# A change to a kernel

A Trainium2 kernel in raw Bass. Each change is traced through the code before it is run; then its result is given, and at the end why.

## The inputs

From the reference program:

~~~python
D_MODEL = 1024
BATCH = 1
SEQ = 2048
DEPTH = 1
RW_HEADS = 8
RW_HEAD_DIM = 64
RW_WIDTH = RW_HEADS * RW_HEAD_DIM
DECAY_LORA = 64
AAA_LORA = 64
GATE_LORA = 128
GN_EPS = 64e-5
NSA_HEADS = 8
NSA_KV_HEADS = 2
NSA_HEAD_DIM = 64
NSA_WIDTH = NSA_HEADS * NSA_HEAD_DIM
NSA_KV_WIDTH = NSA_KV_HEADS * NSA_HEAD_DIM
CMP_BLOCK = 32
CMP_STRIDE = 16
SEL_BLOCK = 64
N_SELECT = 8
WINDOW = 512
Q_BLOCK = 128
N_NSA_BRANCH = 3
FORCE_SCORE = 1e6
NEG_INF = -1e30
N_GROUPS = 4
EXPERTS_PER_GROUP = 8
N_EXPERTS = N_GROUPS * EXPERTS_PER_GROUP
TOP_K = 2
D_EXPERT = 512
ROW_BLOCK = 128
PLE_DIM = 256
NORM_EPS = 1e-6
RW_SIZES = (RW_WIDTH, RW_WIDTH, RW_WIDTH, DECAY_LORA, AAA_LORA, GATE_LORA)
REST_SIZES = (NSA_WIDTH, NSA_KV_WIDTH, NSA_KV_WIDTH, NSA_KV_WIDTH, NSA_KV_WIDTH,
              NSA_KV_WIDTH, NSA_KV_WIDTH, N_NSA_BRANCH * NSA_HEADS, D_MODEL, D_MODEL)
RW_IN = 3 * RW_WIDTH + DECAY_LORA + AAA_LORA + GATE_LORA
kernel_name = 'hybrid_rwkv7_nsa_hiermoe_block'
~~~

The reference program's inputs, by name, type and shape:

~~~text
x: float32 [1, 2048, 1024]
p: float32 [1, 1, 2048, 256]
g_mix: float32 [1, 1024]
w_in: float32 [1, 1024, 5144]
mu_shift: float32 [1, 1792]
rw_w0: float32 [1, 512]
rw_w2: float32 [1, 64, 512]
rw_a0: float32 [1, 512]
rw_a2: float32 [1, 64, 512]
rw_g2: float32 [1, 128, 512]
rw_k_k: float32 [1, 512]
rw_k_a: float32 [1, 512]
rw_r_k: float32 [1, 8, 64]
rw_ln_w: float32 [1, 512]
rw_ln_b: float32 [1, 512]
cmp_pos_k: float32 [1, 32, 64]
cmp_pos_v: float32 [1, 32, 64]
cmp_k_w1: float32 [1, 2048, 64]
cmp_k_w2: float32 [1, 64, 64]
cmp_v_w1: float32 [1, 2048, 64]
cmp_v_w2: float32 [1, 64, 64]
nsa_gate_b: float32 [1, 24]
w_up_rwkv: float32 [1, 512, 1024]
w_up_nsa: float32 [1, 512, 1024]
w_out: float32 [1, 1024, 1024]
g_ffn: float32 [1, 1024]
w_group: float32 [1, 1024, 4]
b_group: float32 [1, 4]
w_router: float32 [1, 1024, 32]
b_router: float32 [1, 32]
w_exp_gate_up: float32 [1, 32, 1024, 1024]
w_exp_down: float32 [1, 32, 512, 1024]
w_ple_proj: float32 [1, 256, 1024]
g_ple_norm: float32 [1, 1024]
g_ple_gate_in: float32 [1, 1024]
w_ple_gate: float32 [1, 1024, 1024]
g_final: float32 [1024]
~~~

## The kernel

This version passes the check below. Parts that the changes do not touch are left out, as marked.

~~~python
from contextlib import ExitStack
import math
import numpy as np
import concourse.bass as bass
from concourse import mybir
F32 = mybir.dt.float32
F32R = mybir.dt.float32r
I32 = mybir.dt.int32
ALU = mybir.AluOpType
ACT = mybir.ActivationFunctionType
AX = mybir.AxisListType
P = 128
D = 1024
S = 2048
DC = D // P
NT = S // P
# ... lines 17 to 23 left out
NSA_HEADS, KV_HEADS = 8, 2
Q_PER_KV = NSA_HEADS // KV_HEADS
# ... lines 26 to 53 left out
        self.before, self.per = self.n, per
# ... lines 55 to 58 left out
class Stage:
    def __init__(self, nc, ctx, name):
        self.nc, self.ctx, self.name, self.numbers = nc, ctx, name, []
    def sb(self, name, shape, dt=F32):
        return self.ctx.enter_context(self.nc.sbuf_tensor(f"{self.name}_{name}", shape, dt))
    def ps(self, name, shape, dt=F32):
# ... lines 65 to 69 left out
    def lasting_sem(self, name, whole):
        return whole.enter_context(self.nc.semaphore(f"{self.name}_{name}"))
# ... lines 72 to 109 left out
QCH = QT // CH
N_RW = RW_IN // P
N_COLS = Z_ROWS // P + 1
# ... lines 113 to 116 left out
class Fill:
    def __init__(self):
# ... lines 119 to 126 left out
        self.at = {job: n for n, job in enumerate(self.jobs)}
# ... lines 128 to 130 left out
        self.first, steps = [], 0
        for kind, _, _ in self.jobs:
# ... lines 133 to 140 left out
        at = self.first[lead]
        for _ in range(PREP_SLOTS):
# ... lines 143 to 145 left out
        for upto, goal in ((SLOTS * (QCH - 1) - 4, self.first[self.at[("cols", 1, N_RW)]]),
# ... lines 147 to 149 left out
            n, begin, done = upto - done, at, upto
            for s in range(n):
                end = begin + (goal - begin) * (s + 1) // n
# ... lines 153 to 155 left out
        for q in range(1, NQ):
            last = self.first[self.at[("cols", q - 1, N_COLS - 1)]]
# ... lines 158 to 163 left out
def stage_front(nc, A, Z, x_t, early):
    H = RW_HEADS
    F = Fill()
# ... lines 167 to 170 left out
    with ExitStack() as ctx:
# ... lines 172 to 207 left out
        ident = st.sb("ident", [P, P])
# ... lines 209 to 226 left out
        turned, scored, w_made, u_made, s_made, o_made = (
            st.sem(n) for n in ("turned", "scored", "w_made", "u_made", "s_made", "o_made"))
# ... lines 229 to 236 left out
        block = st.block()
        W = A["w_in"][0].rearrange("(c p) n -> p c n", p=P)
        flat = lambda t: t.rearrange("p h t -> p (h t)")
# ... lines 240 to 242 left out
        half = lambda i: slice(i * B64, (i + 1) * B64)
        by32 = lambda t: t.rearrange("p (h n) -> p h n", n=B32)
        by64 = lambda t: t.rearrange("p (h n) -> p h n", n=B64)
        def width(j):
            return N_GATE if j == GATE_TILE else P
# ... lines 248 to 263 left out
        def _(sync):
# ... lines 265 to 279 left out
            def load_z(c):
                last = F.tile_no[F.at[("cols", c // QCH, N_RW - 1)]]
# ... lines 282 to 321 left out
            def diagonal_back(c):
                sync.wait_ge(blk_w, 64 * (c + 1))
                for r in range(2):
                    own = slice(r * B16, (r + 1) * B16)
                    sync.dma_start(blk[quad(r), :, :], Z["diag"].rearrange("q h i n -> (q h) i n")[:, own, own]).then_inc(blk_in, 16)
            def inverses_out(c):
                sync.wait_ge(y16_ok, c + 1)
                sync.wait_ge(d16_in, 64 * c)
                for r in range(2):
                    own = slice(r * B16, (r + 1) * B16)
# ... lines 332 to 347 left out
            for c in range(NCH):
                if c == NCH - 3:
                    sync.wait_ge(split_ok, DC * (NQ - 1))
                    for a, n in enumerate(("k", "v")):
                        for d in range(2):
                            own = slice(d * HD, (d + 1) * HD)
# ... lines 354 to 435 left out
        def _(pe):
# ... lines 437 to 482 left out
            def lora(c):
# ... lines 484 to 486 left out
                for i in range(PAIRS):
                    own = slice(i * P, (i + 1) * P)
# ... lines 489 to 541 left out
            def diagonal(c):
                pe.wait_ge(in_ok, c + 1)
                for i in range(PAIRS):
                    for s in range(2):
                        own = slice(s * HD, (s + 1) * HD)
# ... lines 547 to 551 left out
            def chunk(c):
# ... lines 553 to 563 left out
                for i in range(PAIRS):
                    if i:
                        pe.wait_ge(m_ok, 8 * c + 2 * i)
                    for n, src in enumerate((bt, kt)):
                        for s in range(2):
                            own = slice(s * HD, (s + 1) * HD)
# ... lines 570 to 692 left out
        def _(act):
# ... lines 694 to 814 left out
            def chunk(c):
# ... lines 816 to 843 left out
                act.copy(C64[quad(1), :, 0:B32], by32(eb[quad(1), 1, 0:H * B32])).then_inc(c2_ok, 1)
# ... lines 845 to 849 left out
                act.copy(X3[half(1), :, :], by64(xb[half(1), 1, :])).then_inc(x3_ok, 1)
                slot()
                act.wait_ge(w_made, c + 1)
                act.copy(flat(Wt[:, :, :]), cb[:, 1, :]).then_inc(wt_ok, 1)
# ... lines 854 to 861 left out
                act.copy(flat(o[:, k, :, :]), xb[:, 0, :]).then_inc(o_ok, 1)
# ... lines 863 to 872 left out
        def _(dve):
            v = Chain(dve, vec)
            wide = lambda t, n: t.rearrange("p (i o) -> p i o", o=1).to_broadcast([t.shape[0], t.shape[1], n])
            per = lambda n: wide(par[:, n, :], CH)
            def low(m):
                if m >= n_tiles:
                    return
                dve.wait_ge(wh_ok, m + 1)
                cols_ = width(F.jobs[tile_at[m]][2])
                dve.tensor_tensor(w_r[:, m % 2, :, 0:cols_].bitcast(F32R), w_raw[:, m % 2, :, 0:cols_], w_h[:, m % 2, :, 0:cols_],
                                  ALU.subtract).then_inc(wr_ok, 1)
# ... lines 884 to 892 left out
            def ended(n, kind, q, j):
                if kind == "turn":
# ... lines 895 to 897 left out
                    own = slice(t * P, (t + 1) * P)
                    dve.wait_ge(turn_h, m + 1)
                    dve.tensor_tensor(hT_r[:, 4 * h:4 * h + 4, own].bitcast(F32R), by4(fb[:, n % 2, :]), hT_h[:, 4 * h:4 * h + 4, own],
                                      ALU.subtract).then_inc(turn_out, 1)
# ... lines 902 to 910 left out
            def split(q, c):
                dve.wait_ge(split_h, DC * (q - 1) + c + 1)
                dve.tensor_tensor(hT_r[:, c, :].rearrange("p (a t) -> p a t", a=QCH).bitcast(F32R), x_t[:, :, c * P:(c + 1) * P],
                                  hT_h[:, c, :].rearrange("p (a t) -> p a t", a=QCH), ALU.subtract).then_inc(split_ok, 1)
# ... lines 915 to 927 left out
            def center(c):
                dve.wait_ge(mean_made, c + 1)
                dve.tensor_tensor(flat(o[:, c % 2, :, :]), flat(o[:, c % 2, :, :]), cb[:, 0, :], ALU.subtract).then_inc(cen_ok, 1)
# ... lines 931 to 1045 left out
            def chunk(c):
# ... lines 1047 to 1051 left out
                for s in range(2):
                    own = slice(s * HD, (s + 1) * HD)
# ... lines 1054 to 1077 left out
                dve.transpose(flat(D2[:, 1, :, :]), flat(D2[:, 0, :, :])).then_inc(d1_ok, 1)
# ... lines 1079 to 1102 left out
                dve.tensor_copy(invT[half(0), :, half(1)], by64(eb[half(0), 1, :])).then_inc(inv_ok, 1)
# ... lines 1104 to 1112 left out
                dve.tensor_copy(flat(U[:, :, :]), cb[:, 0, :]).then_inc(u_ok, 1)
# ... lines 1114 to 1120 left out
                for s in range(2):
                    own = slice(s * HD, (s + 1) * HD)
                    v.mark(dve.tensor_tensor(state[own, :, :], mid[own, :, own],
                                             eb[own, 0, 0:PAIRS * HD].rearrange("p (i d) -> p i d", i=PAIRS), ALU.add))
                v.wait()
                dve.tensor_tensor(state[:, :, :], state[:, :, :], wide(dec[:, k, 1, :], HD), ALU.mult).then_inc(s_ok, 1)
# ... lines 1127 to 1139 left out
            scale_keys(NCH + 1, NCH - 1)
            affine(NCH - 1)
            add_bonus(NCH - 1)
            gated(NCH - 1)
CMP_BLOCK, CMP_STRIDE, SEL_BLOCK, N_SELECT, WINDOW = 32, 16, 64, 8, 512
N_CMP = (S - CMP_BLOCK) // CMP_STRIDE + 1
N_SEL = S // SEL_BLOCK
HIGHEST = 3e38
WIN, SEL = 0, 1
RUN = 1024
class Plan:
# ... lines 1151 to 1157 stand in the diff
                self.units.append((*pairs[n + ahead], WIN))
            self.units.append((t, g, SEL))
        self.at = {unit: u for u, unit in enumerate(self.units)}
# ... lines 1161 to 1168 stand in the diff
        self.small = self.at[WINDOW // P + 1, KV_HEADS - 1, SEL] + 1
# ... lines 1170 to 1186 stand in the diff
        later = self.n + 2 * self.FRONTS_APART
        for n in reversed(range(len(pairs))):
            t, g = pairs[n]
# ... lines 1190 to 1196 stand in the diff
        for n, (t, g) in enumerate(pairs):
            out = self.out_step[n]
            marks += [(out - 10, 0, n, "scores", t, g), (out - 4, 1, n, "turn", t, g), (out, 2, n, "out", t, g)]
            marks += [(out - 9, 0.3, n, "exps", t, g), (out - 7, 0.6, n, "inverse", t, g), (out + 3, 2.5, n, "select", t, g)]
            pool += [(out - 6, 0, n, "normalise", t, g), (out - 3, 0.5, n, "add_heads", t, g), (out, 2, n, "open", t, g),
                     (out + 4, 0.7, n, "choose", t, g), (max(self.begin[self.at[t, g, SEL]] - 2, out + 4), 1, n, "bias", t, g)]
            if g == 0 and t + 2 < NT:
                pool.append((self.last[self.at[t + 2, 1, SEL]] + 1, 2, n, "take_q", t, 0))
# ... lines 1205 to 1211 stand in the diff
        self.pool = [what[3:] for what in sorted(pool)]
        self.misc = {}
        for step, _, _, kind, t, k in sorted(marks):
            if kind == "exps":
                put(self.act, step, kind, t, k)
                continue
            if kind in ("inverse", "select", "totals"):
                put(self.dve, step, kind, t, k)
                continue
            self.misc[kind, t, k] = len(self.misc)
            put(self.pe, step, kind, t, k)
            put(self.dve if kind == "scores" else self.act, step, kind, t, k)
        self.tail = 6
        for t, g in pairs:
# ... lines 1226 to 1231 stand in the diff
        t, _, b = self.units[u]
        return max(0, t - WINDOW // P) if b == WIN else 0
    def width(self, u):
        return (self.units[u][0] + 1 - self.low(u)) * P
    def home(self, u):
# ... lines 1237 to 1251 stand in the diff
        for v in range(u):
            start = self.home(v)[1]
            if self.units[v][2] == SEL and max(column, start) < min(column + self.width(u), start + self.width(v)):
# ... lines 1255 to 1261 stand in the diff
            return -1, 0
        if u >= self.small + 2:
            return f[u - 2], f[u - 1]
# ... lines 1265 to 1276 stand in the diff
def stage_nsa(nc, A, Z, shared, early):
    G, R = KV_HEADS, Q_PER_KV
    outer = ExitStack()
    with outer:
        kp = Stage(nc, outer, "at")
        k_hi, k_lo = (kp.sb(n, [P, 2, G, S]) for n in ("k_hi", "k_lo"))
        v2 = kp.sb("v2", [P, 2, NT, G, P])
        kcmp = kp.sb("kcmp", [P, P])
        vcmp = kp.sb("vcmp", [P, G, HD])
        gates = kp.sb("gates", [P, NT, N_GATE])
        ident = kp.sb("ident", [P, P])
        KINDS = ((ROW_KW, ROW_VW), (ROW_KS, ROW_VS))
        F = Plan()
# ... lines 1290 to 1296 left out
        qf = take(QF * R * P).rearrange("p (k h t) -> p k h t", k=QF, h=R)
# ... lines 1298 to 1300 left out
        q_raw = kp.sb("q_raw", [P, G, R, P])
        q_s = kp.sb("q_s", [P, 2, G, R, P])
        q_in, q_high, q_ok = (kp.lasting_sem(n, Z["whole"]) for n in ("q_in", "q_high", "q_ok"))
        qf_in = [kp.lasting_sem(f"qf_in{k}", Z["whole"]) for k in range(QF)]
        def q_rows(t, g):
            return Z["z"][ROW_Q + g * R * HD:ROW_Q + (g + 1) * R * HD, :].rearrange("(h d) s -> d h s", d=HD)[:, :, t * P:(t + 1) * P]
# ... lines 1307 to 1315 left out
        def split_q(pool, o):
# ... lines 1317 to 1319 left out
            every, rest = slice(0, P), slice(HD, P)
# ... lines 1321 to 1323 left out
            pool.tensor_tensor(whole(q_s, rest).bitcast(F32R), raw(rest), whole(q_s, rest), ALU.subtract).then_inc(q_ok, 1)
            pool.wait_ge(q_ok, o + 1)
        with ExitStack() as ctx:
# ... lines 1327 to 1344 left out
            tabs, in_g, in_w, id_ok, hid_made, pos_ok, hid_ok, out_made, out_ok, turned, v_high, v_ok, w2_clear = (
# ... lines 1346 to 1379 left out
            def _(pool):
# ... lines 1381 to 1400 left out
                for h in range(2):
                    half = slice(h * 64, h * 64 + 64)
# ... lines 1403 to 1416 left out
            def _(pe):
                def turn_v(n):
# ... lines 1419 to 1424 left out
                    ins.then_inc(turned, 1)
# ... lines 1426 to 1458 left out
            def _(act):
                def high(i):
                    br, g = i // G, i % G
                    act.wait_ge(in_k[i], 32)
                    act.copy(k_hi[:, br, g, :].bitcast(F32R), key_rows(i)).then_inc(k_high, 1)
# ... lines 1464 to 1469 left out
                for a in range(2):
                    act.copy(pos_p[:, a:a + 1], out[0:HD, POS + a:POS + a + 1]).then_inc(pos_ok, 1)
# ... lines 1472 to 1477 left out
                def values(n):
                    act.wait_ge(turned, n + 1)
# ... lines 1480 to 1495 left out
            def _(dve):
                def low(i):
                    br, g = i // G, i % G
                    dve.wait_ge(k_high, i + 1)
                    dve.tensor_tensor(k_lo[:, br, g, :].bitcast(F32R), key_rows(i), k_hi[:, br, g, :], ALU.subtract).then_inc(k_ok, 1)
                def value_rests(n):
                    dve.wait_ge(v_high, n + 1)
                    at = (slice(None), n // 4, slice(n % 4 * 4, n % 4 * 4 + 4), slice(None))
                    dve.tensor_tensor(v2[at + (slice(HD, P),)].bitcast(F32R), tp[:, n % 4, :].rearrange("p (t g d) -> p t g d", t=4, g=G),
                                      v2[at + (slice(0, HD),)], ALU.subtract).then_inc(v_ok, 1)
# ... lines 1506 to 1522 left out
        with ExitStack() as ctx:
# ... lines 1524 to 1532 left out
            UR = 8
            least, total = st.sb("least", [P, UR, 2, R]), st.sb("total", [P, UR, R])
            weight = st.sb("weight", [P, R])
            PT = 3
            p_hi, p_lo = st.sb("p_hi", [P, PT, R, P]), st.sb("p_lo", [P, PT, R, P])
            oT = st.sb("oT", [P, R, P])
            y, yT = st.sb("y", [P, Y, G, R, HD]), st.sb("yT", [P, NSA_W // P, P])
            s_bank, t_bank = st.ps("s_bank", [P, 2, RUN]), st.ps("t_bank", [P, 2, 512])
            o_bank, misc = st.ps("o_bank", [P, 512]), st.ps("misc", [P, 512])
            tabs = st.sem("tabs")
            s_made, s_read, exp_ok, turned, hi_ok, lo_ok, pv_made, ot_ok = (
                st.sem(n) for n in ("s_made", "s_read", "exp_ok", "turned", "hi_ok", "lo_ok", "pv_made", "ot_ok"))
# ... lines 1545 to 1558 left out
            flat = lambda a: a.rearrange("p h t -> p (h t)")
# ... lines 1560 to 1562 left out
            def sc_of(u):
                side, column = F.home(u)
                return (sc_even, sc_odd)[side][:, :, column:column + F.width(u)]
# ... lines 1566 to 1573 left out
            def _(pool):
# ... lines 1575 to 1582 left out
                def take_q(t):
                    pool.wait_ge(s_made, F.run_end[F.at[t + 2, G - 1, SEL]])
# ... lines 1585 to 1591 left out
                def add_heads(t, g):
# ... lines 1593 to 1596 left out
                    for h in range(2, R):
                        pool.wait_ge(added, (R - 1) * f + h - 1)
                        pool.tensor_tensor(total_p, total_p, pct[0:N_CMP, h, :], ALU.add).then_inc(added, 1)
                pv = Chain(pool, pool_vec)
                def open_y(t, g):
# ... lines 1602 to 1608 left out
                    own = y_of(t)[:, g, :, :]
                    if F.out_is_first(t, g):
                        pool.tensor_tensor(own, by_head(room_o), wide_heads(gate_of(t, g, 0)), ALU.mult).then_inc(opened, 1)
                    else:
                        pv.link(pool.tensor_tensor(by_head(room_o), by_head(room_o), wide_heads(gate_of(t, g, 0)), ALU.mult))
                        pool.tensor_tensor(own, own, by_head(room_o), ALU.add).then_inc(opened, 1)
# ... lines 1615 to 1621 left out
                def add(t, j):
                    g, b = j // 2, j % 2
                    u, own = F.at[t, g, b], y_of(t)[:, g, :, :]
# ... lines 1625 to 1627 left out
                    if b == WIN and not F.out_is_first(t, g):
                        pool.tensor_tensor(own, by_head(room_b), wide_heads(weight[:, :]), ALU.mult).then_inc(y_ok, 1)
                    else:
                        pv.link(pool.tensor_tensor(by_head(room_b), by_head(room_b), wide_heads(weight[:, :]), ALU.mult))
                        pool.tensor_tensor(own, own, by_head(room_b), ALU.add).then_inc(y_ok, 1)
                    pool.wait_ge(y_ok, u + 1)
                def bias(t, g):
                    f, keys = front_no(t, g), (t + 1) * P
                    blocks = keys // SEL_BLOCK
# ... lines 1637 to 1639 left out
                    if F.table_free(u):
                        pool.wait_ge(s_read, F.table_free(u))
                    pool.tensor_tensor(tg[:, column:column + keys].rearrange("p (n b) -> p n b", n=blocks),
                                       t_sel[:, S - t * P:S - t * P + keys].rearrange("p (n b) -> p n b", n=blocks),
                                       sel[:, f % SELS, 0:blocks].rearrange("p (n o) -> p n o", o=1).to_broadcast([P, blocks, SEL_BLOCK]),
# ... lines 1645 to 1664 left out
            def _(pe):
                def misc_free(n):
                    pe.wait_ge(misc_read, n)
                def event(kind, t, k):
                    n = F.misc[kind, t, k]
                    if kind == "scores":
                        own = slice(k * HD, (k + 1) * HD)
                        pe.wait_ge(qf_in[order(t) % QF], 32 * (order(t) // QF + 1))
                        misc_free(n)
                        for h in range(R):
                            ins = pe.matmul(misc[:, h * P:h * P + N_CMP], qf[own, order(t) % QF, h, :], kcmp[own, 0:N_CMP], start=True, stop=True)
                    if kind == "turn":
                        pe.wait_ge(pc_ok, front_no(t, k) + 1)
                        misc_free(n)
                        for h in range(R):
                            ins = pe.transpose(misc[0:N_CMP, h * P:(h + 1) * P], pc[:, h, 0:N_CMP], ident[:, :])
                    if kind == "out":
                        misc_free(n)
                        pe.wait_ge(added, (R - 1) * (front_no(t, k) + 1))
                        pe.matmul(misc[:, R * HD:R * HD + N_SEL], heads_sum[0:N_CMP, :], overlap[0:N_CMP, :], start=True, stop=True)
                        for h in range(R):
                            ins = pe.matmul(misc[:, h * HD:(h + 1) * HD], pct[0:N_CMP, h, :], vcmp[0:N_CMP, k, :], start=True, stop=True)
                    if kind == "back":
                        pe.wait_ge(ot_ok, F.at[t, k // 2, k % 2] + 1)
                        misc_free(n)
                        for h in range(R):
                            ins = pe.matmul(misc[:, h * HD:(h + 1) * HD], oT[:, h, :], pair[:, :], start=True, stop=True)
                    if kind == "turn_y":
                        pe.wait_ge(y_ok, F.at[t, G - 1, SEL] + 1)
                        misc_free(n)
                        for c in range(NSA_W // P):
                            ins = pe.transpose(misc[:, c * P:(c + 1) * P], y_of(t)[:, c // 2, 2 * (c % 2):2 * (c % 2) + 2, :]
# ... lines 1697 to 1710 stand in the diff
                    pe.wait_ge(q_ok, order(t) + 1)
                    if i >= 2:
                        pe.wait_ge(s_read, i - 1)
                    key = F.low(u) * P + at
                    for c in range(0, wide, 512):
                        size = min(512, wide - c)
                        dst = s_bank[:, i % 2, c:c + size]
                        for n, k in enumerate((k_hi, k_lo)):
                            ins = pe.matmul(dst, q_s[:, t % 2, g, h, :].bitcast(F32R),
# ... lines 1720 to 1734 stand in the diff
                        turn(n)
                    if 0 <= n - 2 < F.n:
                        weigh(n - 2)
                    for what in F.pe.get(n, ()):
                        event(*what)
                    for i, u, h, at, wide, last in F.runs_at.get(n, ()):
                        score(i, u, h, at, wide)
            @block.scalar
            def _(act):
                def event(kind, t, k):
                    f = front_no(t, k)
                    n = F.misc.get((kind, t, k))
                    if kind == "exps":
                        act.wait_ge(misc_read, F.misc["scores", t, k] + 1)
                        for h in range(R):
# ... lines 1750 to 1752 left out
                    if kind == "turn":
# ... lines 1754 to 1756 left out
                        act.copy(flat(pct[0:N_CMP, :, :]), misc[0:N_CMP, :]).then_inc(misc_read, 1)
                    if kind == "out":
                        act.wait_ge(misc_made, n + 1)
                        act.copy(room_o, misc[:, 0:R * HD + N_SEL]).then_inc(misc_read, 1)
                    if kind == "back":
                        act.wait_ge(misc_made, n + 1)
                        act.copy(room_b, misc[:, 0:R * HD]).then_inc(misc_read, 1)
                    if kind == "turn_y":
# ... lines 1765 to 1767 left out
                        act.copy(flat(yT[:, :, :]), misc[:, :]).then_inc(misc_read, 1)
# ... lines 1769 to 1771 left out
                def exp(i, u, h, at, wide):
                    act.wait_ge(s_read, i + 1)
                    sc, size = sc_of(u), at + wide
                    act.activation(sc[:, h, 0:size], sc[:, h, 0:size], ACT.Exp, scale=-1.0,
                                   bias=least[:, u % UR, 1 if at else 0, h:h + 1], accum_out=total[:, u % UR, h:h + 1]).then_inc(exp_ok, 1)
                def take_out(n, u):
                    act.wait_ge(pv_made, n - 1)
                    if u:
                        act.wait_ge(y_ok, u)
                    act.copy(flat(oT[:, :, :]), o_bank[:, :]).then_inc(ot_ok, 1)
                for n in STEPS:
                    ended = F.block[n - 2][0] if 0 <= n - 2 < F.n and n - 1 == F.first[F.block[n - 2][0] + 1] else None
# ... lines 1784 to 1800 stand in the diff
                    if ended is not None and not early:
                        take_out(n, ended)
                act.wait_ge(y_out, NT * 16)
            @block.vector
            def _(dve):
                v = Chain(dve, vec)
                def compressed_scores(n, t, g):
                    dve.wait_ge(misc_made, n + 1)
                    for h in range(R):
                        ins = dve.tensor_tensor_reduce(
                            out=pc[:, h, 0:N_CMP], in0=misc[:, h * P:h * P + N_CMP],
                            in1=t_cmp[:, P - t * (P // CMP_STRIDE):P - t * (P // CMP_STRIDE) + N_CMP],
                            scale=-SLOPES[g * R + h], scalar=HIGHEST, op0=ALU.add, op1=ALU.min, accum_out=cst[:, 0, h:h + 1])
# ... lines 1814 to 1825 left out
                def totals(t, j):
                    u = F.at[t, j // 2, j % 2]
                    dve.wait_ge(exp_ok, R * (u + 1))
                    dve.reciprocal(total[:, u % UR, :], total[:, u % UR, :]).then_inc(tot_ok, 1)
                def event(kind, t, k):
# ... lines 1831 to 1835 left out
                    if kind == "select":
                        select(t, k)
                    if kind == "totals":
                        totals(t, k)
                def mask(i, u, h, at, wide):
                    t, g, b = F.units[u]
                    dve.wait_ge(s_made, i + 1)
                    if b == SEL:
                        dve.wait_ge(tg_ok, front_no(t, g) + 1)
                        column = F.home(u)[1] + at
# ... lines 1846 to 1864 stand in the diff
                        mask(i, u, h, at, wide)
N_GROUPS, PER_GROUP = 4, 8
N_EXPERTS = N_GROUPS * PER_GROUP
D_EXPERT = 512
MAX_BLOCKS = 2 * S // P + N_EXPERTS
N_LOGITS = N_GROUPS + N_EXPERTS
FINAL = N_EXPERTS + 2
def stage_mix(nc, A, Z, keep):
    lg = keep["lg"]
    with ExitStack() as ctx:
        st = Stage(nc, ctx, "mx")
        YC = RW_W // P
        TW = 256
# ... lines 1878 to 1885 left out
        part = st.sb("part", [P, 2, TW])
# ... lines 1887 to 1890 left out
        ident, stat = st.sb("ident", [P, P]), st.sb("stat", [P, 2, 4])
# ... lines 1892 to 1900 left out
        squares, ms_ok, roots, xn_ok, turned, ht_ok, l_made, l_ok = (
            st.sem(n) for n in ("squares", "ms_ok", "roots", "xn_ok", "turned", "ht_ok", "l_made", "l_ok"))
        stored, h_out = st.sems("stored", TB), st.sem("h_out")
        block = st.block()
        tile = lambda b, t: b * TB + t
        column = lambda d: slice(d * P, (d + 1) * P)
# ... lines 1907 to 1909 left out
        def _(sync):
# ... lines 1911 to 1919 left out
            def load_gates(b, half):
                if b:
                    sync.wait_ge(ups_read, DC * (b - 1) + HALF * (half + 1))
                for n in range(2):
                    at = ROW_MERGE + n * D + half * HALF * P
                    sync.dma_start(mg[:, n, half * HALF:(half + 1) * HALF, :], Z["z"][at:at + HALF * P, b * TW:(b + 1) * TW]
                                   .rearrange("(c p) s -> p c s", p=P)).then_inc(mg_in[half], 16)
# ... lines 1927 to 1987 left out
        def _(pe):
# ... lines 1989 to 2000 left out
            def project(b, t):
                if b:
                    pe.wait_ge(out_ok, tile(b - 1, t) + 1)
                own = slice(t * P, (t + 1) * P)
                for n in range(2):
                    half = slice(n * 512, (n + 1) * 512)
# ... lines 2007 to 2014 left out
            def turn(m, half):
                pe.wait_ge(xn_ok, m + 1)
                pe.wait_ge(ht_ok, 2 * m + half)
                for c in range(HALF):
                    ins = pe.transpose(tp[:, c * P:(c + 1) * P], xn[:, (half * HALF + c) * P:(half * HALF + c + 1) * P], ident[:, :])
                ins.then_inc(turned, 1)
# ... lines 2021 to 2054 left out
        def _(act):
            def up_highs(d):
                act.wait_ge(w_in[d % RAW], 32 * (d // RAW + 1))
                act.copy(up_h[:, :, :, column(d)].bitcast(F32R), up_slot(d)).then_inc(up_high, 1)
            def wo_highs(c):
                act.wait_ge(w_in[c % RAW], 32 * (DC // RAW) + 16 * (c // RAW + 1))
                act.copy(wo_h[:, c, :].bitcast(F32R), slots[c % RAW]).then_inc(wo_high, 1)
# ... lines 2062 to 2064 left out
            def square(m):
                act.wait_ge(out_ok, m + 1)
                act.wait_ge(turned, 2 * m)
# ... lines 2068 to 2072 left out
            def take_turned(m, half):
                act.wait_ge(turned, 2 * m + half + 1)
                act.wait_ge(l_made, m)
                act.copy(hT[:, half * HALF:(half + 1) * HALF, :].rearrange("p c t -> p (c t)"), tp[:, :]).then_inc(ht_ok, 1)
# ... lines 2077 to 2105 left out
        def _(dve):
            v = Chain(dve, vec)
            def up_rests(d):
                dve.wait_ge(up_high, d + 1)
                dve.tensor_tensor(up[:, :, :, column(d)].bitcast(F32R), up_slot(d), up_h[:, :, :, column(d)],
                                  ALU.subtract).then_inc(up_ok, 1)
            def wo_rests(c):
                dve.wait_ge(wo_high, c + 1)
                dve.tensor_tensor(wo[:, c, :].bitcast(F32R), slots[c % RAW], wo_h[:, c, :], ALU.subtract).then_inc(wo_ok, 1)
# ... lines 2115 to 2122 left out
            def mix(b, d):
# ... lines 2124 to 2132 left out
                split(v, part[:, 0, :], mixed_h[:, d, :], mixed[:, d, :]).then_inc(mixed_ok, 1)
# ... lines 2134 to 2186 left out
def stage_route(nc, A, Z, keep, wx):
# ... lines 2188 to 2190 left out
    with ExitStack() as ctx:
# ... lines 2192 to 2194 left out
        gmax, gsum, g_at, m1, m2, at, ratio, total = (small(n) for n in ("gmax", "gsum", "g_at", "m1", "m2", "at", "ratio", "total"))
# ... lines 2196 to 2204 left out
        ident = wx["ident"]
# ... lines 2206 to 2209 left out
        CHUNK = NT // 4
# ... lines 2211 to 2213 left out
        block = st.block()
# ... lines 2215 to 2223 left out
        def _(pool):
# ... lines 2225 to 2239 left out
            half = slice(0, DC // 2)
# ... lines 2241 to 2244 left out
        def _(pe):
            pe.wait_ge(init, 6)
            pe.wait_ge(hots_ok, 1)
            flat = both[:, :, :].rearrange("p e t -> p (e t)")
# ... lines 2249 to 2258 left out
        def _(act):
# ... lines 2260 to 2264 left out
            for h in range(2):
                half = slice(h * DC // 2, (h + 1) * DC // 2)
                act.copy(gate_w[:, 0, half, :].bitcast(F32R), raw[:, 0, :].rearrange("p (c n) -> p c n", c=DC)[:, half, :]).then_inc(high_ok, 1)
        @block.vector
        def _(dve):
# ... lines 2270 to 2272 left out
            wide = lambda t, n: t.to_broadcast([P, NT, n])
# ... lines 2274 to 2281 left out
            groups = lg[:, :, 0:N_GROUPS]
# ... lines 2283 to 2314 left out
            flat = lambda t: t[:, :, :].rearrange("p e t -> p (e t)")
# ... lines 2316 to 2337 left out
            for n in range(2):
                for k in range(NT // CHUNK):
                    own = slice(k * CHUNK, (k + 1) * CHUNK)
# ... lines 2341 to 2358 left out
def stage_experts(nc, A, Z, keep, wx, last):
    ends = keep["ends"]
    with ExitStack() as ctx:
        st = Stage(nc, ctx, "ex")
        FC = D_EXPERT // P
        PART = DC * D_EXPERT
# ... lines 2365 to 2375 left out
        ident = wx["ident"]
        tp, gu, tph, yps = st.ps("tp", [P, 2, 512]), st.ps("gu", [P, 2, 512]), st.ps("tph", [P, 512]), st.ps("yps", [P, 2, 512])
        zeros_ok, z_out = st.sem("zeros_ok"), st.sem("z_out")
        idx_ok, x_in, turned, xh_ok, xt_ok, gate_made, up_made = (
# ... lines 2380 to 2382 left out
        block = st.block()
# ... lines 2384 to 2386 left out
        def part(p, k):
# ... lines 2388 to 2396 left out
        def blocks(eng, e, body):
# ... lines 2398 to 2405 left out
        def _(sync):
# ... lines 2407 to 2430 left out
            for p in (GATE, UP):
                sync.wait_ge(parts_ok, 3 * N_EXPERTS + p + 1)
                own = slice(p * DC // 2, (p + 1) * DC // 2)
# ... lines 2434 to 2505 left out
        def _(act):
            def high(i, k, p):
                act.wait_ge(raw_in[p], (2 * i + k + 1) * 16)
                for h in range(2):
                    half = slice(h * PART // 2, (h + 1) * PART // 2)
# ... lines 2511 to 2548 left out
        def _(dve):
            def rest(i, k, p):
                e = 2 * i + k
                for h in range(2):
                    half = slice(h * PART // 2, (h + 1) * PART // 2)
# ... lines 2554 to 2587 left out
def final_weights(last):
    flat = last["raw"][:, :, :].rearrange("p k n -> p (k n)")
    cut = lambda a, n: flat[:, a * D:(a + n) * D].rearrange("p (c n) -> p c n", n=D)
    return cut(0, DC), cut(DC, PLE // P), flat[:, (DC + 2) * D:(DC + 3) * D], flat[:, (DC + 3) * D:(DC + 4) * D]
def stage_moe(nc, A, Z):
    with ExitStack() as ctx:
# ... lines 2594 to 2597 left out
        with ExitStack() as kept:
            ks = Stage(nc, kept, "wk")
            raw, g_in = ks.sb("raw", [P, 3, DC * D_EXPERT]), ks.sb("g_in", [P, DC])
            last = dict(raw=raw, g_in=g_in, raw_in=[ks.lasting_sem(f"last_in{k}", Z["whole"]) for k in range(3)])
# ... lines 2602 to 2609 left out
def stage_final(nc, A, Z, keep, last):
    out_row, weight = keep["out_row"], keep["weight"]
    with ExitStack() as ctx:
# ... lines 2613 to 2628 left out
        total, mean, root, inv = (st.sb(n, [P, 2, 3]) for n in ("total", "mean", "root", "inv"))
        ident, warm = st.sb("ident", [P, P]), st.sb("warm", [P, 2])
# ... lines 2631 to 2637 left out
        xn_ok, turned, xth_ok, xt_ok, p_turned, pth_ok, pt_ok = (
            st.sem(n) for n in ("xn_ok", "turned", "xth_ok", "xt_ok", "p_turned", "pth_ok", "pt_ok"))
        e_made, e_ok, half_made, sig_ok = (st.sem(n) for n in ("e_made", "e_ok", "half_made", "sig_ok"))
        block = st.block()
        SLOTS_ = range(-2, NT + 1)
        has = lambda t: 0 <= t < NT
        halves = lambda a: a.rearrange("p (n c) -> p n c", n=2)
# ... lines 2645 to 2687 left out
        def _(pe):
# ... lines 2689 to 2702 left out
            def embed(t):
# ... lines 2704 to 2707 left out
                for n in range(2):
                    half = slice(n * 512, (n + 1) * 512)
# ... lines 2710 to 2713 left out
            def gate(t, n):
# ... lines 2715 to 2717 left out
                half = slice(n * 512, (n + 1) * 512)
# ... lines 2719 to 2805 left out
        def _(dve):
            v = Chain(dve, vec)
            def low(c):
                dve.wait_ge(wh_ok, c + 2)
                if c < 0:
                    dve.tensor_tensor(w_p[:, :, :].bitcast(F32R), proj_raw, w_ph[:, :, :], ALU.subtract).then_inc(w_ok, 1)
                    return
                dve.scalar_tensor_tensor(out=w_g[:, c, :].bitcast(F32R), in0=gate_raw[:, c, :], scalar=g_in[:, c:c + 1],
                                         in1=w_gh[:, c, :], op0=ALU.mult, op1=ALU.subtract).then_inc(w_ok, 1)
# ... lines 2815 to 2887 left out
def build_program(nc, A, out):
    Z = {n: nc.dram_tensor(f"s_{n}", shape, dt).ap() for n, (shape, dt) in _SCRATCH.items()}
    Z["y"] = out
    with ExitStack() as whole, nc.semaphore("passed") as passed, \
# ... lines 2892 to 2915 left out
~~~

## The check

Each version is built for the chip and then run in the instruction-level simulator with its race detector on. The run must end, and the outputs must be finite and agree with the reference within bounds. A version can fail by a data race, a semaphore race, a deadlock, NaN or inf, wrong values, a read of memory that it has not written, or a refusal by the build. The simulator fills memory that was never written with NaN and refuses most reads of bytes that still belong to an earlier tile. The race detector takes semaphore waits and drains, with what follows from them, as order. Queue order serves between TensorE's matmuls and transposes, except in the row-tile case below; on another engine it does not order a compute instruction's write after an earlier compute instruction's read, whatever the distance. It also counts as data races, when nothing orders them, two engines on one PSUM bank and 32-partition quadrant, reads included; two matmuls from different row tiles of one tiling mode into one bank and quadrant; and two Pool instructions in which different Q7 cores both read or both write the same 16 partitions, the cores being counted from each operand's start partition. A wait on an engine's compute instruction covers its earlier compute instructions. Most reads of SBUF or PSUM bytes last written under another tensor's name are refused, padding included.

## Change 1, to the kernel above

~~~diff
--- before.py
+++ after.py
@@ -1151,7 +1151,7 @@
     Y_RING, FRONTS_APART, TABLE_STEPS, TURN_BEHIND, TURN_LATER = 3, 7, 8, 5, 1
     def __init__(self):
         pairs = [(t, g) for t in reversed(range(NT)) for g in range(KV_HEADS)]
-        ahead = 2
+        ahead = 1
         self.units = [(t, g, WIN) for t, g in pairs[:ahead]]
         for n, (t, g) in enumerate(pairs):
             if n + ahead < len(pairs):
@@ -1161,8 +1161,11 @@
         self.first, self.block = [], []
         for u, (t, g, b) in enumerate(self.units):
             self.first.append(len(self.block))
-            for kb in range(self.low(u), t + 1):
-                self.block.append((u, kb))
+            if self.in_halves(u):
+                for heads in ((0, 1), (2, 3)):
+                    self.block += [(u, heads, tuple(range(kb, min(kb + 2, t + 1)))) for kb in range(0, t + 1, 2)]
+            else:
+                self.block += [(u, tuple(range(Q_PER_KV)), (kb,)) for kb in range(self.low(u), t + 1)]
         self.n = len(self.block)
         self.first.append(self.n)
         f = self.first
@@ -1170,17 +1173,23 @@
         self.runs_at, self.run_end, self.begin, self.last = {}, [], [], []
         total = 0
         for u in range(len(self.units)):
-            width = self.width(u)
-            runs = [(h, at, min(RUN, width - at)) for at in range(0, width, RUN) for h in range(Q_PER_KV)]
-            begin, end = self.place_of_runs(u)
-            if u:
-                begin = max(begin, self.last[u - 1])
-            for i, (h, at, wide) in enumerate(runs):
-                step = max(begin + i * max(end - begin, 1) // len(runs), self.taken(u, at, wide) - 1)
-                self.runs_at.setdefault(step, []).append((total, u, h, at, wide, at + wide == width))
-                if i == 0:
-                    self.begin.append(step)
-                total += 1
+            width, halves = self.width(u), self.in_halves(u)
+            if halves:
+                runs = [(h, at, min(RUN, width - at)) for h in range(Q_PER_KV) for at in range(0, width, RUN)]
+                groups = [runs[:len(runs) // 2], runs[len(runs) // 2:]]
+            else:
+                groups = [[(h, at, min(RUN, width - at)) for at in range(0, width, RUN) for h in range(Q_PER_KV)]]
+            for part, runs in enumerate(groups):
+                begin, end = self.place_of_half(u, part) if halves else self.place_of_runs(u)
+                if u:
+                    begin = max(begin, step if part else self.last[u - 1])
+                for i, (h, at, wide) in enumerate(runs):
+                    step = max(begin + i * max(end - begin, 1) // len(runs), self.taken(u, h, at, wide) - 1)
+                    assert step < self.needed(u, h)
+                    self.runs_at.setdefault(step, []).append((total, u, h, at, wide, at + wide == width))
+                    if i == part == 0:
+                        self.begin.append(step)
+                    total += 1
             self.last.append(step)
             self.run_end.append(total)
         self.out_step = [0] * len(pairs)
@@ -1190,7 +1199,7 @@
             u = self.at[t, g, SEL]
             later = min(self.begin[u] - (self.TABLE_STEPS if self.reused(u) else 7 if t else 6), later - self.FRONTS_APART)
             self.out_step[n] = later
-        self.out_step[0] = max(self.out_step[0], 4)
+        self.out_step[0] = max(self.out_step[0], self.out_step[1] - self.FRONTS_APART)
         self.pe, self.act, self.dve, self.pool = {}, {}, {}, []
         put = lambda table, step, *what: table.setdefault(step, []).append(what)
         marks, pool = [], []
@@ -1205,7 +1214,7 @@
         self.lead = -min(m[0] for m in marks)
         for u, (t, g, b) in enumerate(self.units):
             marks.append((f[u + 1] + 2, 3, u, "back", t, 2 * g + b))
-            marks.append((f[u] + 1, 3.5, u, "totals", t, 2 * g + b))
+            marks.append((self.needed(u, Q_PER_KV - 1) + 1, 3.5, u, "totals", t, 2 * g + b))
             pool.append((f[u + 1] + 2, 3, u, "add", t, 2 * g + b))
         for t in range(NT):
             marks.append((f[self.at[t, 1, SEL] + 1] + (self.TURN_BEHIND if t >= self.TURN_LATER else 3 if t else 4), 4, NT - t, "turn_y", t, 0))
@@ -1226,6 +1235,9 @@
             before = [v for v in range(t + 1, NT) if self.y_home(v) == self.y_home(t)]
             if before:
                 assert self.misc["turn_y", before[0], 0] < min(self.misc["out", t, g], self.misc["back", t, 2 * g + WIN])
+    def columns(self, n):
+        _, heads, kbs = self.block[n]
+        return len(heads) * len(kbs) * P
     def y_home(self, t):
         return t % self.Y_RING if t >= RUN // P else (1, 4, 3, 2, 0, 1, 4, 3)[t]
     def low(self, u):
@@ -1237,15 +1249,23 @@
         t, _, b = self.units[u]
         if u >= self.small:
             return ((0, 0), (1, 2 * (WINDOW + P)), (1, WINDOW + P), (1, 0))[(u - self.small) % 4]
-        return u % 2, RUN * (u // 2 % 2) if b == SEL and t < RUN // P else 0
-    def taken(self, u, at, wide):
+        return 1 if b == SEL else 0, RUN * (u // 2 % 2) if b == SEL and t < RUN // P else 0
+    def in_halves(self, u):
+        t, _, b = self.units[u]
+        return b == SEL and t >= RUN // P
+    def half(self, u):
+        return (self.units[u][0] + 2) // 2
+    def needed(self, u, h):
+        return self.first[u] + (h // 2 * self.half(u) if self.in_halves(u) else 0)
+    def taken(self, u, h, at, wide):
         side, column = self.home(u)
         need = 0
         for v in range(u):
             other, start = self.home(v)
             end = min(column + at + wide, start + self.width(v))
             if other == side and max(column + at, start) < end:
-                need = max(need, self.first[v] + (end - start + P - 1) // P)
+                blocks = (end - start + P - 1) // P
+                need = max(need, self.needed(v, h) + ((blocks + 1) // 2 if self.in_halves(v) else blocks))
         return need
     def table_free(self, u):
         column, ends = self.home(u)[1], [0]
@@ -1255,7 +1275,12 @@
                 ends.append(self.run_end[v])
         return max(ends)
     def reused(self, u):
-        return 5 <= u < len(self.units) and self.units[u][2] == self.units[u - 2][2] == SEL and self.units[u][0] >= RUN // P
+        return 4 <= u < len(self.units) and self.in_halves(u)
+    def place_of_half(self, u, part):
+        f = self.first
+        if not self.reused(u):
+            return (f[u] - 2, f[u] + 3) if part else (f[u - 1] + 1, f[u] - 2)
+        return (f[u - 1], f[u] + 3) if part else (f[u - 2] + self.half(u - 2), f[u - 1])
     def place_of_runs(self, u):
         f = self.first
         if u == 0:
@@ -1265,12 +1290,10 @@
         if u >= self.small:
             half = (f[self.small] + f[self.small - 1]) // 2
             return (f[u - 1], half) if u == self.small else (half, f[u - 1])
-        if self.reused(u):
-            return f[u - 2] + RUN // P - 1, f[u] - 2
-        if self.reused(u + 1):
-            return f[u - 1], min(f[u] - 2, f[u - 1] + RUN // P - 1)
+        if self.in_halves(u - 1):
+            return f[u - 1] + 3, f[u - 1] + self.half(u - 1)
         if u > self.at[RUN // P, KV_HEADS - 1, SEL]:
-            return (f[u - 1], (2 * f[u] + f[u - 1]) // 3) if u % 2 == 0 else (self.last[u - 1] + 1, f[u] - 2)
+            return (f[u - 1], (2 * f[u] + f[u - 1]) // 3) if self.units[u][2] == WIN else (self.last[u - 1] + 1, f[u] - 2)
         return f[u - 1], f[u] - 2
     def out_is_first(self, t, g):
         return self.misc["out", t, g] < self.misc["back", t, 2 * g + WIN]
@@ -1697,14 +1720,14 @@
                                                .rearrange("p h d -> p (h d)"), ident[:, :])
                     ins.then_inc(misc_made, 1)
                 def turn(n):
-                    u, kb = F.block[n]
-                    if n == F.first[u]:
-                        pe.wait_ge(exp_ok, R * (u + 1))
+                    u, heads, kbs = F.block[n]
+                    if n == F.needed(u, heads[0]):
+                        pe.wait_ge(exp_ok, R * u + heads[-1] + 1)
                     if n >= 2:
                         pe.wait_ge(lo_ok, n - 1)
-                    at = (kb - F.low(u)) * P
-                    for h in range(R):
-                        ins = pe.transpose(t_bank[:, n % 2, h * P:(h + 1) * P], sc_of(u)[:, h, at:at + P], ident[:, :])
+                    for i, (kb, h) in enumerate((kb, h) for kb in kbs for h in heads):
+                        at = (kb - F.low(u)) * P
+                        ins = pe.transpose(t_bank[:, n % 2, i * P:(i + 1) * P], sc_of(u)[:, h, at:at + P], ident[:, :])
                     ins.then_inc(turned, 1)
                 def score(i, u, h, at, wide):
                     t, g, b = F.units[u]
@@ -1720,15 +1743,17 @@
                                             k[:, b, g, key + c:key + c + size].bitcast(F32R), start=n == 0, stop=n == 1)
                     ins.then_inc(s_made, 1)
                 def weigh(n):
-                    u, kb = F.block[n]
+                    u, heads, kbs = F.block[n]
                     t, g, b = F.units[u]
-                    first, last = n == F.first[u], n + 1 == F.first[u + 1]
                     pe.wait_ge(lo_ok, n + 1)
-                    if first and u:
+                    if n == F.first[u] and u:
                         pe.wait_ge(ot_ok, u)
-                    for p in (p_hi, p_lo):
-                        ins = pe.matmul(o_bank[:, :], v2[:, b, kb, g, :].bitcast(F32R), flat(p[:, n % PT, :, :]).bitcast(F32R),
-                                        start=first and p is p_hi, stop=last and p is p_lo)
+                    wide = len(heads) * P
+                    for j, kb in enumerate(kbs):
+                        for p in (p_hi, p_lo):
+                            ins = pe.matmul(o_bank[:, heads[0] * P:heads[0] * P + wide], v2[:, b, kb, g, :].bitcast(F32R),
+                                            flat(p[:, n % PT, :, :])[:, j * wide:(j + 1) * wide].bitcast(F32R),
+                                            start=kb == F.low(u) and p is p_hi, stop=kb == t and p is p_lo)
                     ins.then_inc(pv_made, 1)
                 for n in STEPS:
                     if 0 <= n < F.n:
@@ -1784,17 +1809,18 @@
                     early = ended is not None and n > F.first[ended] + 2
                     done = [run for run in F.runs_at.get(n - 1, ()) if run[5]]
                     for i, u, h, at, wide, last in done:
-                        if F.first[u] == n:
+                        if F.needed(u, h) == n:
                             exp(i, u, h, at, wide)
                     if 0 <= n < F.n:
                         act.wait_ge(turned, n + 1)
                         if n >= PT:
                             act.wait_ge(pv_made, n - PT + 1)
-                        act.copy(flat(p_hi[:, n % PT, :, :]).bitcast(F32R), t_bank[:, n % 2, :]).then_inc(hi_ok, 1)
+                        own = slice(0, F.columns(n))
+                        act.copy(flat(p_hi[:, n % PT, :, :])[:, own].bitcast(F32R), t_bank[:, n % 2, own]).then_inc(hi_ok, 1)
                     if early:
                         take_out(n, ended)
                     for i, u, h, at, wide, last in done:
-                        if F.first[u] != n:
+                        if F.needed(u, h) != n:
                             exp(i, u, h, at, wide)
                     for what in F.act.get(n, ()):
                         event(*what)
@@ -1846,19 +1872,20 @@
                         table = tg[:, column:column + wide]
                     else:
                         table = t_win[:, WK - wide:WK]
-                    if F.taken(u, at, wide):
-                        dve.wait_ge(turned, F.taken(u, at, wide))
+                    if F.taken(u, h, at, wide):
+                        dve.wait_ge(turned, F.taken(u, h, at, wide))
                     slot = least[:, u % UR, 1 if at else 0, h:h + 1]
                     if at:
-                        dve.wait_ge(s_read, i - R + 1)
+                        dve.wait_ge(s_read, i if F.in_halves(u) else i - R + 1)
                     dve.tensor_tensor_reduce(out=sc_of(u)[:, h, at:at + wide], in0=s_bank[:, i % 2, 0:wide], in1=table,
                                              scale=-SLOPES[g * R + h], scalar=least[:, u % UR, 0, h:h + 1] if at else HIGHEST,
                                              op0=ALU.add, op1=ALU.min, accum_out=slot).then_inc(s_read, 1)
                 for n in STEPS:
                     if 0 <= n < F.n:
                         dve.wait_ge(hi_ok, n + 1)
-                        dve.tensor_tensor(flat(p_lo[:, n % PT, :, :]).bitcast(F32R), t_bank[:, n % 2, :], flat(p_hi[:, n % PT, :, :]),
-                                          ALU.subtract).then_inc(lo_ok, 1)
+                        own = slice(0, F.columns(n))
+                        dve.tensor_tensor(flat(p_lo[:, n % PT, :, :])[:, own].bitcast(F32R), t_bank[:, n % 2, own],
+                                          flat(p_hi[:, n % PT, :, :])[:, own], ALU.subtract).then_inc(lo_ok, 1)
                     for what in F.dve.get(n, ()):
                         event(*what)
                     for i, u, h, at, wide, last in F.runs_at.get(n, ()):
~~~

### Trace

1. Hunks in order.
- `ahead = 1`: unit order becomes WIN p0, WIN p1, SEL p0, WIN p2, SEL p1, and so on.
- `block` entries become (u, heads, kbs). SEL units with t>=8 are walked by head pairs.
- Run placement: per-half groups, an assert, `taken` per head.
- `out_step[0]` follows `out_step[1]`. `totals` moves to the second half.
- New `columns`, `in_halves`, `half`, `needed`, `place_of_half`; changed `home`, `taken`, `reused`, `place_of_runs`.
- PE `turn` (t_bank, exp_ok) and `weigh` (o_bank, p_hi, p_lo, start/stop).
- ACT: when `exp` is issued, width of the p_hi copy. DVE: waits in `mask`, width of the p_lo subtraction.

2. Unit numbers. For n>=1, WIN pn is u=2n-1; SEL pn is u=2n+2 up to n=30, and SEL p31 is 63. `in_halves` holds for n=0..15, u=2,4..32. `home` puts SEL on side 1 and WIN on side 0 below `small`. WIN is at most 640 wide, and the old even units already put WIN there. `small` = 44+1 = 45. From there the cycle gives WIN p23 (0,0), SEL p22 (1,1280), WIN p24 (1,640), SEL p23 (1,0), all inside 2048.

3. Blocks. t=15: pairs (0,1)..(14,15), 8 entries per head pair, 16 in all; `half` = 17//2 = 8. t=8: 9 key blocks, 5 entries per pair, the last with one kb; `half` = 5, `columns` = 256 there. Starts: f[0]=0, f[1]=5, f[2]=10, f[3]=26, f[4]=31.

4. Does the assert fire, or does a step run backwards? Non-monotone steps would issue run i+1 before run i, against the counts that the waits on s_made and s_read assume.
- u=0: all at -1, below 0.
- u=1: place (0,3), but WIN 0 holds the same columns, so `taken`=5 and every step is 4, below 5.
- u=2: part 0 (6,8) gives 6,6,7,7; part 1 (8,13) gives 8,9,10,11, below needed 18.
- u=3: (13,18) gives 13,14,15,16, below 26.
- u=4: part 0 (18,26) gives 18,20,22,24. `taken` for heads 0,1 reaches 10+8=18, so at most 17. Part 1 (26,34) gives 26,28,30,32; `taken` reaches 26, so 25; needed is 39.

The risk is that `taken` for (h0, at 1024) exceeds that for (h1, at 0). The begin of each part is never less than the largest `taken`-1, so the max never picks it. Monotone.

5. Edge of the halves. u=33: begin f[32]+3, end +5, steps +3,+3,+4,+4. u=34 (t=7, column 1024) overlaps u=32 in 1024..1152: blocks 9, so needed+5. `taken`-1 is f[32]+4 for heads 0,1 and +9 for heads 2,3; placed steps are +5,+7,+9,+11. Monotone, and below f[34]=f[32]+15. u=45: side 0 against WIN 43, `taken`=f[44]=begin. u=46: columns 1280..1920 against u=42 at 1024..1792, `taken`=f[43]. u=47: 640..1152 against u=44, `taken`=f[45], the begin. Closed.

6. Does any write to `sc` land on columns still to be transposed? DVE waits `turned >= F.taken(u, h, at, wide)`. For u=4, heads 0,1 wait at most 18: transposes 10..17 are the pairs of heads 0,1 of u=2. Heads 2,3 wait at most 26. With at=0, 8 blocks give 4 entries, kb 0..7. PE does `turn(step)` before scores of that step, and `taken` <= step+1, so the wait can always be met.

7. Exps. Halves order runs head-major, so `exp_ok` after head h is 4u+h+1, matching `R * u + heads[-1] + 1` (+2, then +4). Others wait 4u+4. ACT issues an exp at run step+1, before the copy if that equals `needed`; the assert excludes later ones. Earlier runs never have a larger `needed`, so order is kept.
The second piece of a row reads `least[..., 0]`: `dve.wait_ge(s_read, i)` covers run i-1, the same head's first piece. The branch `i-R+1` has no trips with at>0 now, since other units are at most 1024 wide. The exp waits s_read i+1 and reads slot 1. Closed.

8. Layout. `turn` puts (kb, h) at i = 2j + h index; `weigh` reads `j * wide`, wide=256, into o_bank columns `heads[0] * P`, 0 or 256. For whole units wide=512 and j=0, as before. Partial entries write, copy and subtract 256 columns and read only j=0, so no unwritten columns are touched.

9. Accumulation in one bank: heads 2,3 start at kb=0 with start=True, after heads 0,1. The Trainium skill's PSUM page says this clears has_written bits across the whole 2 KiB bank, not the data. Does that spoil columns 0..255? Their group ended with kb==t before it, and no later matmul of this unit adds there, so the data stays. kb=1 in the first entry has start=False and adds to set bits. `take_out` reads the bank after all entries: `pv_made` >= f[u+1]. The next unit's first weigh waits ot_ok. Closed.

10. Rings. p slots: ACT waits `pv_made, n - PT + 1`, DVE follows hi_ok. t_bank: PE waits lo_ok n-1. Both are counted in entries, one increment each. `totals` at needed(u,3)+1 waits exp_ok 4(u+1), whose last exp is at ACT step <= needed; the marks remain in u order, before `add` at f[u+1]+2.

11. Fronts at the start. begin[2]=6 and begin[4]=18, so out_step[1]=10 and out_step[0]=max(-1,3)=3. Select(0) is at DVE step 6, choose(0) and bias(0) at Pool 7, yet the masks of u=2 are at DVE step 6. Does this lock? DVE runs events before masks, so select(0) is issued. Pool has add_heads(1) at (7,0.5) before choose(0): it needs the ACT turn event of step 6, which needs PE's event, placed before PE's scores of step 6. Normalise(1) is at 4, inverse(1) at 3. ACT's take_out(0) at step 6 waits pv_made 5, PE weigh(4), also before. Nothing before bias(0) needs a mask of u=2. PE blocks at run 10 until bias(0), then proceeds. The `add` of unit 0 sorts after bias(0), key 3.
ACT's out(1) rewrites room_o at step 10: its copy(10) waits turned 11, hence lo_ok 10, issued on DVE after select(0); open(0) precedes add_heads(1) on Pool, which out(1) waits for.

12. Table reuse: bias for u=4 at 16 waits run_end[2], last step 11. In general the last run of u-2 is at f[u-2]+1 and bias is at f[u-2]+half-2, at least +3. Closed. Q reuse: WIN (t,0) now follows SEL (t+1,0), later than before, after `take_q`. y ring: out(1,0) is about 30 steps before the end, turn_y(6) about 72, so the printed assert holds; out(2,0) at -44 and out(0,0) at -16 likewise.

13. Tail. With the end as 0, f[61..63] = -3,-2,-1. Take_out(61) at ACT step -1 needs add(60), whose back is also at step -1; `early` is false there (-1 > -1 fails), so it is issued after the events. Take_out(60) at -2 is early and needs add(59) from -3. No cycle. Fronts in flight between choose and bias: at most two (26 chosen at -40, 27 at -33, bias(26) at -27, 28 at -26), which is fewer than the three of the old order. `SELS` is in omitted lines, but need only falls.

14. Weighing: no fault was found. The riskiest new access is DVE writing heads 0,1 of u while PE still transposes heads 2,3 of u-2 in the same buffer; `dve.wait_ge(turned, F.taken(u, h, at, wide))` closes it. The second start in o_bank is closed by the finished first group. The remaining risk lies in omitted waits of the fronts. The forecast is a pass.

Verdict before the run: it passes the check (chance of passing: 86 in 100).

### Result

The version passed the check. It also gave the right result on a Trainium2 chip.

## Why change 1 passed

A near version failed with a data race:

~~~text
RaceCondition: Single-core race (core 0)
WRITE(aq_pc) without proper synchronization with prior op WRITE(aq_pc) which is Pool instruction #576, but this WRITE is only synchronized with Pool instructions through #573.
Prior Instruction I-17187 :  PL TensorTensor wait:S[aq_inv_ok]>=1 out=[dt.float32@aq_pc_set:[[512, 128], [128, 4], [1, 127]]] in=[dt.float32@aq_pc_set:[[512, 128], [128, 4], [1, 127]], dt.float32@aq_cst_set+8:[[12, 128], [1, 4], [0, 127]]] op=AluOpType.mult  update:S[aq_pc_ok]++1
[cut]
~~~

From that version to this one:

~~~diff
--- before.py
+++ after.py
@@ -1200,5 +1200,5 @@
             later = min(self.begin[u] - (self.TABLE_STEPS if self.reused(u) else 7 if t else 6), later - self.FRONTS_APART)
             self.out_step[n] = later
-        self.out_step[0] = max(self.out_step[0], 4)
+        self.out_step[0] = max(self.out_step[0], self.out_step[1] - self.FRONTS_APART)
         self.pe, self.act, self.dve, self.pool = {}, {}, {}, []
         put = lambda table, step, *what: table.setdefault(step, []).append(what)
~~~

The weak place is the opening, where two fronts share the single buffer `pc`. With `begin[4]` = 18, `out_step[1]` is 10; front 0 would start from -1. The new line `max(self.out_step[0], self.out_step[1] - self.FRONTS_APART)` gives 3. Then "turn" of front 0 falls at -1 and "scores" of front 1 at 0, so `self.misc` numbers the turn first. PE's turn waits `pc_ok`, ACT's copy follows it, and PE's next scores pass `misc_free(n)`. DVE's `misc_made` wait inherits that chain before `compressed_scores` overwrites `pc`.

In the near version `max(self.out_step[0], 4)` gave 4. Both marks fell at step 0, and sort keys 0 and 1 put scores of front 1 ahead of turn of front 0. DVE could then write `pc` with nothing covering Pool's normalisation. The message names that Pool write: I-17187, waiting `S[aq_inv_ok]>=1` and raising `aq_pc_ok`, hence front 0. The later write is not named; it is likely front 1's `compressed_scores`. The deciding rule, taken from the message, is that a write must be synchronised with the earlier write. The floor of 4 was harmless only while front 1 stood at least 7 later; no printed number shows the old spacing.

The trace in hindsight. The forecast was right, but no step tested `pc`; step 11 found 3 and 10 and checked only locks and `room_o`.
Step 11, "hence lo_ok 10": turn(10) waits `lo_ok` 9, still after select(0).
Steps 12 and 13 leaned on left-out lines for `take_q` and `SELS`. The pass settles the doubt about omitted front waits for this schedule.

To carry over. When a change shifts a software-pipelined schedule, recompute the spacing at the first items, where a fixed floor may override the normal distance. Then check, for each single-buffered tile, that the earlier item's last reader is numbered before the next item's writer in the chain of waits.
